# A change to a kernel

A Trainium2 kernel in Tile. Each change is traced through the code before it is run; then its result is given, and at the end why.

## The inputs

From the reference program:

~~~python
D_MODEL = 1024
BATCH = 1
SEQ = 512
DEPTH = 1
HEAD_DIM = 64
NSA_HEADS = 8
NSA_KV_HEADS = 2
SWA_HEADS = 8
SWA_KV_HEADS = 2
N_HEADS = NSA_HEADS + SWA_HEADS
MIX_WIDTH = N_HEADS * HEAD_DIM
CMP_LEN = 32
CMP_STRIDE = 16
CMP_HIDDEN = 128
SEL_LEN = 64
N_SEL = 16
NSA_WINDOW = 512
NSA_Q_BLOCK = 64
SWA_WINDOW = 128
SWA_Q_BLOCK = 128
D_FF = 2816
CONV_W = 3
PLE_DIM = 256
RMS_EPS = 1e-6
NEG_INF = -1e30
FORCE_BONUS = 1e6
NSA_Q_W = NSA_HEADS * HEAD_DIM
NSA_KV_W = NSA_KV_HEADS * HEAD_DIM
NSA_GATE_W = 3 * NSA_HEADS
SWA_Q_W = SWA_HEADS * HEAD_DIM
SWA_KV_W = SWA_KV_HEADS * HEAD_DIM
IN_SPLITS = [NSA_Q_W] + [NSA_KV_W] * 6 + [NSA_GATE_W, SWA_Q_W, SWA_KV_W, SWA_KV_W]
IN_WIDTH = sum(IN_SPLITS)
IN_SPLIT_POINTS = [int(v) for v in np.cumsum(IN_SPLITS)[:-1]]
DEPTH_2 = 2
CHUNK = 64
N_META = 16
N_HEADS_A = 8
D_A = N_HEADS_A * HEAD_DIM
N_IDX_HEADS = 8
IDX_DIM = HEAD_DIM
TOPK_MAX = 256
POOL_WINDOWS = (2, 4, 8, 16)
N_POOL_GROUPS = len(POOL_WINDOWS)
Q_BLOCK = 128
def setup_inputs(seed=0):
    out = dict(first_inputs(seed))
    for name, value in second_inputs(seed + 1).items():
        if name != "x":
            out[name + "_2"] = value
    return out
def setup_inputs(seed=0):
    import zlib
    import numpy as np
    out = dict(_drawn_inputs(seed))
    spreads = {}
    factors = {'cmp_pe_k': 8.0,
     'cmp_pe_v': 5.604,
     'attn_post_g': 3.424,
     'mlp_pre_g': 3.224,
     'conv_b': 8.0,
     'mlp_post_g': 4.817,
     'meta_tokens_2': 4.492,
     'norm_gain_2': 3.274,
     'q_norm_gain_2': 8.0,
     'k_norm_gain_2': 8.0,
     'pool_b_2': 8.0}
    for name, (base, spread) in spreads.items():
        noise = np.random.default_rng([zlib.crc32(name.encode()), seed]).standard_normal(out[name].shape)
        drawn = base * np.exp(spread * noise) if base else spread * noise
        out[name] = jnp.asarray(drawn.astype(out[name].dtype))
    for name, factor in factors.items():
        out[name] = (out[name] * factor).astype(out[name].dtype)
    return out
~~~

## The kernel

This version passes the check below. Parts that the changes do not touch are left out, as marked.

~~~python
from contextlib import ExitStack
import numpy as np
import concourse.bass as bass
import concourse.tile as tile
from concourse import mybir
F32 = mybir.dt.float32
F32R = mybir.dt.float32r
BF16 = mybir.dt.bfloat16
AF = mybir.ActivationFunctionType
ALU = mybir.AluOpType
AX = mybir.AxisListType
PSUM = bass.MemoryType.PSUM
S = 512
D = 1024
META = 16
T = S + META
NQ = 4
DFF = 2816
HD = 64
EPS = 1e-6
BIG = 1e30
MARK = -3.0e38
K_TOP = 128
LAYERS = 2
WSLOT = 8 * 264
FAR = 1e33
NQT = 6
NCOPY = 2
NSUB = 4
SWA_AT = 3
SLOPE = [float(np.float32(2.0 ** (-(h + 1) / 2))) for h in range(16)]
TOK = [slice(16 + 128 * i, 144 + 128 * i) for i in range(NQ)]
ALL = slice(META, T)
def f32(ap):
    return ap.bitcast(F32)
class Kernel:
    def __init__(self, nc, tc, a, out, dbg=None):
        self.nc, self.tc, self.a, self.out, self.dbg = nc, tc, a, out, dbg or {}
    def dump(self, name, ap):
        if name in self.dbg:
            self.nc.sync.dma_start(self.dbg[name], ap)
    def wload(self, parts, ko, n, split=True):
        nc = self.nc
        raw = self.wraw.tile([128, WSLOT], F32, tag="raw", name="raw")
        rv = raw[:, : ko * n].rearrange("p (k n) -> p k n", k=ko)
        for dst, src in parts(rv):
            nc.sync.dma_start(dst, src)
        if not split:
            return rv
        h = self.wh.tile([128, WSLOT], F32R, tag="wh", name="wh")
        l = self.wl.tile([128, WSLOT], F32R, tag="wl", name="wl")
        hv, lv = h[:, : ko * n], l[:, : ko * n]
        for j, q in enumerate((NCOPY, NSUB)):
            for i in range(q):
                c = slice(ko * i // q * n, ko * (i + 1) // q * n)
                if c.stop == c.start:
                    continue
                if j == 0:
                    nc.scalar.copy(hv[:, c], raw[:, c])
# ... lines 60 to 62 left out
    def wcols(self, w, spans, r0=0, ko=8, step=None, **kw):
        n = sum(b - a for a, b in spans)
        step = step or ko
        def parts(rv):
            for k in range(0, ko, step):
# ... lines 68 to 73 left out
    def wheads(self, w, c0, n):
        def parts(rv):
            for g in range(2):
                yield (rv[g * 64 : g * 64 + 64, :, :],
                       w[g * 256 : g * 256 + 256, c0 : c0 + n].rearrange("(r p) n -> p r n", p=64))
        return parts
    def bmm(self, ps, xh, xl, tok, wh, wl, n0, n1, ko, first=True, last=True):
# ... lines 81 to 84 left out
    def amm(self, ps, wh, wl, wsl, xh, xl, cols, ko):
        for j, (w, x) in enumerate(((wh, xh), (wh, xl), (wl, xh))):
            for k in range(ko):
                for i, c in enumerate(cols):
                    self.nc.tensor.matmul(ps[i], lhsT=w[:, k][:, wsl], rhs=x[:, k, c], start=j == 0 and k == 0,
                                          stop=j == 2 and k == ko - 1)
    def rstd(self, ss, n, width, p=128, post=None):
# ... lines 92 to 100 left out
        ss = self.sm.tile([128, 1], F32, tag="ss", name="ss")
        nc.scalar.activation(junk, x, AF.Square, accum_out=ss[:p])
        return ss[:p]
    def bcast_row(self, src, pool=None, tag="tok"):
# ... lines 105 to 110 left out
        f, ps, left = {}, {}, {}
        for n, (c, tiles) in enumerate(order):
# ... lines 113 to 129 left out
        for k0 in (0, 4):
# ... lines 131 to 137 left out
        y = self.tok.tile([128, D], F32, tag="tok", name="xn")[:p]
# ... lines 139 to 141 left out
    def rows_T(self, dst, srcs, tile=None):
        nc = self.nc
        n = sum(s.shape[0] for s in srcs)
        t = tile or self.tok.tile([128, D], F32, tag="tok", name="rows")
# ... lines 146 to 149 left out
        ps = self.b1([128, 512], "psr")
        nc.tensor.transpose(ps[:, :n], t[:n, :128], self.ident[:n, :n])
        nc.vector.tensor_copy(dst, ps[:, :n])
    def run(self, upto=99):
        nc, tc, a = self.nc, self.tc, self.a
        with ExitStack() as ctx:
# ... lines 156 to 163 left out
            self.ident = self.const.tile([128, 128], F32, name="ident")
# ... lines 165 to 173 left out
            with tc.tile_pool(name="xq", bufs=NQT) as self.xq:
# ... lines 175 to 187 left out
            self.xm = self.tok.tile([128, D], F32, tag="tok", name="xmeta")[:16]
# ... lines 189 to 204 left out
    def attn1(self, upto):
        nc, tc, a = self.nc, self.tc, self.a
        p1, xq = self.ps1, self.xq
        hTh, hTl = self.hTh, self.hTl
        with tc.tile_pool(name="a1", bufs=1) as ap, tc.tile_pool(name="a1k", bufs=1) as kp, \
                tc.tile_pool(name="a1p", bufs=8) as pp, tc.tile_pool(name="a1t", bufs=2) as ptp, \
                tc.tile_pool(name="a1ps1", bufs=1, space=PSUM) as ps1:
            self.b1 = lambda shape, name: ps1.tile(shape, F32, tag="pt", name=name, bufs=2)
# ... lines 213 to 219 left out
            w_kv = lambda c0, gc: self.wcols(w_in, [(c0, c0 + 256)] + ([(1280 + gc, 1288 + gc)] if gc is not None else []),
                                             step=4 if c0 in (768, 1024) else None)
# ... lines 222 to 227 left out
            self.b1 = lambda shape, name: p1.tile(shape, F32, tag="b1", name=name, bufs=1)
# ... lines 229 to 239 left out
            nc.vector.tensor_scalar(nsink, sink, -1.0, None, op0=ALU.mult)
            row0 = ap.tile([128, 8], F32, name="row0")
            nc.scalar.dma_start(row0, a["c_row0"])
            def project(c0, gc=None):
                wh, wl = pre.pop(c0, None) or w_kv(c0, gc)
                n = 256 if gc is None else 264
                if n <= 256:
                    for j in range(2):
                        ps = p1.tile([128, 2, 256], F32, tag="pj", name="psp", bufs=2)
                        for t in range(2):
                            i = 2 * j + t
                            self.bmm(ps[:, t, :n], hTh, hTl, TOK[i], wh, wl, 0, n, 8)
                        yield (2 * j, 2, ps[:, :, :n])
                else:
                    for i in range(4):
                        ps = p1.tile([128, 512], F32, tag="pj", name="psp", bufs=2)
                        self.bmm(ps[:, :n], hTh, hTl, TOK[i], wh, wl, 0, n, 8)
                        nc.scalar.activation(gates[:, i, gc : gc + 8], ps[:, 256:264], AF.Tanh, scale=0.5)
                        yield (i, 1, ps[:, :256].rearrange("p (o n) -> p o n", o=1))
            def dup(t, i, c, ps):
                v = ps.rearrange("p c (g d) -> p c g d", g=2)
                for ci in range(c):
                    nc.scalar.copy(t[:, i + ci, :, 0, :], v[:, ci])
                    nc.vector.tensor_copy(t[:, i + ci, :, 1, :], v[:, ci])
            def k_split(t, name):
                res = []
                K = kp.tile([128, 2, 2, S], F32R, tag="K", name=name, bufs=3)
                for g in range(2):
                    ps = p1.tile([128, S], F32, tag="b1", bufs=1, name="pskt")
                    for i in range(NQ):
                        nc.tensor.transpose(ps[:, i * 128 : i * 128 + 128], t[:, i, g], self.ident)
                    kh, kl = K[:, g, 0], K[:, g, 1]
                    nc.scalar.copy(kh, ps)
                    nc.vector.tensor_sub(kl, ps, f32(kh))
                    res.append((kh, kl))
# ... lines 275 to 284 stand in the diff
                    for ci in range(c):
                        qs = self.tok.tile([128, 4, 2, HD], F32R, tag="tok", name="qs")
                        v = ps[:, ci].rearrange("p (h d) -> p h d", h=4)
                        qf = pp.tile([128, 4, HD], F32, tag="qf", name="qf", bufs=1)
                        nc.vector.tensor_mul(qf, v, slo[:, sc0 : sc0 + 4][:, :, None].to_broadcast([128, 4, HD]))
                        nc.scalar.copy(qs[:, :, 0, :], qf)
                        nc.vector.tensor_sub(qs[:, :, 1, :], qf, f32(qs[:, :, 0, :]))
                        pt = p1.tile([128, 4, 128], F32, tag="b1", bufs=1, name="psqt")
                        for h in range(4):
                            nc.tensor.transpose(pt[:, h], f32(qs[:, h]), self.ident)
                        nc.scalar.copy(QT[i + ci][:, base : base + 4], pt)
            gates = ap.tile([128, NQ, 24], F32, name="gates")
            K_slc, V_slc = kv(768, 0, "s")
            K_win, V_win = kv(1024, 8, "w")
            QT = [xq.tile([128, 8, 128], F32R, tag="QT", name="QT", bufs=NQT) for _ in range(NQ)]
            q_proj(0, 0, QT, 8, 16)
            q_proj(256, 4, QT, 12)
            td = [self.tok.tile([128, NQ, 2, 2, HD], F32, tag="tok", name=f"zd{j}") for j in range(2)]
# ... lines 303 to 305 left out
            nc.vector.tensor_scalar(gates, gates, 0.5, 0.5, op0=ALU.mult, op1=ALU.add)
            cmpr = []
            w1s = self.big.tile([128, 8 * T], F32, tag="big16", name="w1")
            w1 = [w1s[:, j * 2048 : (j + 1) * 2048].rearrange("p (k n) -> p k n", k=16) for j in range(2)]
            for j, nm in enumerate("kv"):
                nc.sync.dma_start(w1[j], a[f"cmp_w1_{nm}"][0].rearrange("(k p) n -> p k n", p=128))
            P_ = lambda name: pp.tile([128, S], F32, tag="P", name=name)
            def compress():
                for j, nm in enumerate("kv"):
                    pe2 = self.sm.tile([128, 16], F32, tag="pe2", name="pe2")
                    self.rows_T(pe2, [a[f"cmp_pe_{nm}"][0].rearrange("(j s) d -> j (s d)", s=2)], P_("rows"))
                    fl = self.tok.tile([128, 16, 2, 31], F32, tag="tok", name="fl")
                    for g in range(2):
                        z = P_("z")
                        ps = p1.tile([128, S], F32, tag="b1", bufs=1, name="psz")
                        for i in range(NQ):
                            nc.tensor.transpose(ps[:, i * 128 : i * 128 + 128], td[j][:, i, g], self.ident)
                        nc.scalar.copy(z[0:64], ps[0:64])
                        nc.vector.tensor_copy(z[64:128, 0 : S - 1], ps[64:128, 1:S])
                        for jh in range(2):
                            src = z[:, 16 * jh : 16 * jh + 496].rearrange("p (n s) -> p s n", s=16)[:, 0:16:2, :]
                            nc.vector.tensor_add(fl[:, 8 * jh : 8 * jh + 8, g, :], src,
                                                 pe2[:, 8 * jh : 8 * jh + 8][:, :, None].to_broadcast([128, 8, 31]))
                    ph = p1.tile([128, 64], F32, tag="b1", bufs=1, name="psh")
# ... lines 330 to 334 left out
                    nc.scalar.copy(x, ph[:, :62])
                    nc.vector.tensor_mul(u, x, x)
                    nc.vector.tensor_scalar(u, u, 0.044715, 1.0, op0=ALU.mult, op1=ALU.add)
                    nc.vector.tensor_mul(u, u, x)
                    nc.scalar.activation(u, u, AF.Tanh, scale=float(np.sqrt(2.0 / np.pi)))
                    hid = ap.tile([128, 2, 32], F32, name=f"hid{nm}")
                    nc.vector.memset(hid, 0.0)
                    nc.vector.scalar_tensor_tensor(hid[:, :, 0:31], u.rearrange("p (g n) -> p g n", g=2), 1.0,
                                                   x.rearrange("p (g n) -> p g n", g=2), op0=ALU.add, op1=ALU.mult)
                    w2 = ap.tile([128, 2, HD], F32, name=f"w2{nm}")
                    for r in range(2):
                        nc.scalar.dma_start(w2[:, r], a[f"cmp_w2_{nm}"][0])
                    nc.vector.tensor_scalar(w2, w2, 0.5, None, op0=ALU.mult)
                    pk = p1.tile([128, 128], F32, tag="b1", bufs=1, name="pskc")
                    if nm == "k":
                        nc.tensor.matmul(pk[:, 0:64], lhsT=w2.rearrange("p r d -> p (r d)"), rhs=hid.rearrange("p g n -> p (g n)"),
                                         start=True, stop=True)
                        ch = ap.tile([128, 2, 32], F32R, name="kch")
                        cl = ap.tile([128, 2, 32], F32R, name="kcl")
                        src = pk[:, 0:64].rearrange("p (g n) -> p g n", g=2)
                        nc.scalar.copy(ch, src)
                        nc.vector.tensor_sub(cl, src, f32(ch))
                        cmpr.extend([ch, cl])
# ... lines 358 to 365 stand in the diff
            KV = [*kv(1816, None, "x")]
            oN = self.big.tile([128, 8 * T], F32R, tag="big16", name="oN")
            self.oT = [[oN[:, k * 4 * S : (k + 1) * 4 * S].rearrange("p (r t) -> p r t", r=4) for k in range(2)]]
            QS = []
            def swa_proj():
                QS.extend(xq.tile([128, 8, 128], F32R, tag="QT", name="QS", bufs=NQT) for _ in range(NQ))
                q_proj(1304, 0, QS, 0)
                q_proj(1560, 4, QS, 4)
                self.oT.append([t_[:, :4, ALL] for t_ in (hTh, hTl)])
            def scores(ps, qt, K, cols):
# ... lines 376 to 401 stand in the diff
                u.P = []
                u.sum = self.sm.tile([128, 4], F32, tag="sum", name="sum")
                u.nm = self.sm.tile([128, 4], F32, tag="nm4", name="nm")
                for r in range(4):
                    h = 4 * u.g + r
                    ps = ps1.tile([128, S], F32, tag="ss", name="pss", bufs=2)
                    scores(ps[:, :n], QT_[u.i][:, h], K[u.g], slice(k0, k0 + n))
                    p_ = pp.tile([128, S], F32, tag="P", name="P")
                    nm = u.nm[:, r : r + 1]
                    nc.vector.tensor_tensor_reduce(p_[:, :n], ps[:, :n], table, slopes[h], init(h),
                                                   op0=ALU.add, op1=ALU.min, accum_out=nm)
                    nc.scalar.activation(p_[:, :n], p_[:, :n], AF.Exp, bias=nm, scale=-1.0, accum_out=u.sum[:, r : r + 1])
# ... lines 414 to 420 stand in the diff
                u = Unit()
                u.g, u.i = g, i
                n = 128 * (i + 1)
                def first():
                    K = (K_slc, K_win)[b]
                    soft(u, QT, K, n, 0, tab[:, S - n :], SLOPE[8:], lambda h: 3e38)
                    u.fac = self.sm.tile([128, 4], F32, tag="fac", name="fac")
                    nc.vector.reciprocal(u.fac, u.sum)
                    nc.vector.tensor_mul(u.fac, u.fac, gate(i, g, 1 + b))
                    scale(u, n)
                def second():
                    if b == 0:
# ... lines 433 to 442 stand in the diff
            def cmp_unit(i):
                def first():
                    kch, kcl = cmpr[:2]
                    pc = ps1.tile([128, 8, 32], F32, tag="pt", name="psc", bufs=2)
                    for h in range(8):
# ... lines 448 to 450 left out
                    sc = pp.tile([128, 8, 32], F32, tag="sc", name="sc", bufs=1)
                    nc.vector.tensor_add(sc, pc, tabc[:, i][:, None, :].to_broadcast([128, 8, 32]))
                    nc.vector.tensor_mul(sc, sc, slo[:, 24:32][:, :, None].to_broadcast([128, 8, 32]))
                    mc = self.sm.tile([128, 8], F32, tag="mc", name="mc")
                    nc.vector.tensor_reduce(mc, sc, axis=AX.X, op=ALU.min)
                    nc.vector.tensor_sub(sc, sc, mc[:, :, None].to_broadcast([128, 8, 32]))
                    nc.scalar.activation(sc, sc, AF.Exp, scale=-1.0)
                    fc = self.sm.tile([128, 8], F32, tag="fc", name="fc")
                    nc.vector.tensor_reduce(fc, sc, axis=AX.X, op=ALU.add)
# ... lines 460 to 463 left out
                    nc.vector.tensor_mul(sc, sc, fc[:, :, None].to_broadcast([128, 8, 32]))
                    cmps[i] = sc
                return first, None
            def swa_unit(i, g):
                u = Unit()
                u.g, u.i = g, i
                k0 = max(0, i - 1) * 128
                n = (i + 1) * 128 - k0
                def first():
                    soft(u, QS, KV[0], n, k0, tabs[:, 256 - n :], SLOPE, lambda h: nsink[:, h : h + 1])
                    es = self.sm.tile([128, 4], F32, tag="es", name="es")
                    nc.vector.tensor_add(es, sink[:, 4 * g : 4 * g + 4], u.nm)
                    nc.scalar.activation(es, es, AF.Exp)
                    nc.vector.tensor_add(es, es, u.sum)
                    u.fac = self.sm.tile([128, 4], F32, tag="fac", name="fac")
                    nc.vector.reciprocal(u.fac, es)
# ... lines 480 to 486 stand in the diff
            for i in range(NQ):
                n4 = [nsa_unit(i, g, b) for g in range(2) for b in range(2)]
                units += n4[:1] + [cmp_unit(i)] + n4[1:]
            for i in range(NQ):
                units += [swa_unit(i, g) for g in range(2)]
            behind = []
            for j, (first, second) in enumerate(units):
# ... lines 494 to 496 left out
                if second is not None:
                    behind.append(second)
                    if len(behind) > 1:
                        behind.pop(0)()
            for second in behind:
                second()
            if upto > 1:
                self.w_o(kp)
# ... lines 505 to 507 left out
    def w_o(self, kp):
        nc, a = self.nc, self.a
        w = a["w_o"][0]
        mixs = [kp.tile([128, 2, D], F32, tag="K", name="mix", bufs=3) for _ in range(2)]
        mix = [mixs[i // 2][:, i % 2] for i in range(NQ)]
        self.x = [self.xq.tile([128, D], F32, tag="QT", name="x1") for _ in range(NQ)]
        gpost = self.bcast_row(a["attn_post_g"][0], self.xq, "QT")
        gpre = self.bcast_row(a["mlp_pre_g"][0], self.xq, "QT")
        for i in range(NQ):
            nc.sync.dma_start(self.x[i], a["x"][0, i * 128 : i * 128 + 128, :])
        def mms(c):
            def parts(rv):
# ... lines 520 to 524 left out
            wh, wl = self.wload(parts, 8, 256)
            def f(ps, i):
                for b, (oh, ol) in enumerate(self.oT):
                    self.bmm(ps, oh, ol, slice(i * 128, i * 128 + 128), wh[:, 4 * b :], wl[:, 4 * b :], 0, 256, 4,
                             first=b == 0, last=b == 1)
# ... lines 530 to 540 left out
        junk = self.tok.tile([128, D], F32, tag="tok", name="junk")
# ... lines 542 to 544 left out
    def mlp(self):
# ... lines 546 to 549 left out
        with tc.tile_pool(name="mlp", bufs=1) as mp, tc.tile_pool(name="mlpt", bufs=2) as tp:
# ... lines 551 to 570 left out
            def down(ms, first, last):
                n = len(ms)
                def mms(c):
                    wh, wl = self.wcols(wd, [(c * 256, c * 256 + 256)], r0=ms[0] * 128, ko=n)
                    def f(ps, i):
                        t = slice(i * 128, i * 128 + 128)
                        for j, (p, w) in enumerate(((0, wh), (1, wh), (0, wl))):
                            for k, m in enumerate(ms):
                                nc.tensor.matmul(ps, lhsT=act[m][p][:, t], rhs=w[:, k], start=j == 0 and k == 0,
                                                 stop=j == 2 and k == n - 1)
                    return f
                def evac(i, pair, ps, done):
                    dst = y[i][:, pair * 512 : pair * 512 + 512]
# ... lines 584 to 608 left out
            pt = self.tok.tile([128, NQ, 256], F32, tag="tok", name="pt")
            nc.scalar.dma_start(pt, a["p"][0, 0].rearrange("(i p) n -> p i n", p=128))
            pTh = self.xq.tile([128, 2, S], F32R, tag="QT", name="pTh")
            pTl = self.tok.tile([128, 2, S], F32R, tag="tok", name="pTl")
# ... lines 613 to 619 left out
            wh, wl = self.wcols(a["w_ple"][0], [(0, D)], ko=2)
# ... lines 621 to 628 left out
            def mms(c):
                wh, wl = self.wcols(a["w_ple_gate"][0], [(c * 256, c * 256 + 256)])
# ... lines 631 to 641 left out
        def f(i):
            i -= i % 2
            t = self.A([128, 2, 2, 256], name)
            return {i: t[:, 0], i + 1: t[:, 1]}
        return f
    def layer(self, l):
# ... lines 648 to 650 left out
        with tc.tile_pool(name="ly", bufs=1) as lp, tc.tile_pool(name="lyp", bufs=2) as pp, \
                ExitStack():
            A, tr = self.A, self.b1
            ss = lambda name: self.ps1.tile([128, 512], F32, tag="b1", name=name, bufs=1)
            Ob = lambda name: self.ps3.tile([128, 512], F32, tag="O", name=name, bufs=1)
# ... lines 656 to 658 left out
            for g, nm in ((gq, "q"), (gk, "k")):
                src = a[f"{nm}_norm_gain_2"][l]
# ... lines 661 to 684 left out
            kvi = self.tok.tile([128, 5, 200], F32, tag="tok", name="kvi")
            wh, wl = self.wcols(w_in, [(512, 640), (2688, 2760)])
# ... lines 687 to 695 left out
            def keys(c0, norm, name):
                kd = self.tok.tile([128, 5, 2, HD], F32, tag="tok", name="kd")
                for j in range(5):
                    p = 128 if j else 16
                    src = kvi[:p, j : j + 1, c0 : c0 + HD]
# ... lines 701 to 706 left out
                kt = (lp.tile([128, 2, T], F32R, name=name) if norm else
                      self.tok.tile([128, 2, T], F32R, tag="tok", name=name))
# ... lines 709 to 719 left out
            def queries(c0, h0, QT, att, meta):
                wh, wl = self.wcols(w_in, [(c0, c0 + 256)])
                for j in range(0 if meta else 1, 5):
# ... lines 723 to 733 left out
                    qs = pp.tile([128, 4, 2, HD], F32R, tag="qs", name="qs", bufs=1)[:p]
                    nc.scalar.copy(qs[:, :, 0], qf)
                    nc.gpsimd.tensor_sub(qs[:, :, 1], qf, f32(qs[:, :, 0]))
                    pt = tr([128, 4, 128], "psqt")
# ... lines 738 to 740 left out
            def new_QT(meta):
                return [lp.tile([128, 8, 16], F32R, name="QTm") if meta else None] + \
                    [lp.tile([128, 8, 128], F32R, tag="QT", name="QT", bufs=4) for _ in range(NQ)]
# ... lines 744 to 755 left out
            full = not last
            c0 = 0 if full else 16
            W = T - c0
            v2 = (lambda v: v.rearrange("p (b n) -> p b n", b=2)) if full else (lambda v: v)
            H1 = [slice(0, 264), slice(264, 528)] if full else [slice(0, 512)]
            HT = [slice(c0 + s.start, c0 + s.stop) for s in H1]
            def a_tile(full, name="psa"):
                t = A([128, 2, 512], name)
                if full:
                    return [t[:, 0, :264], t[:, 1, :264]], t[:, :, :264]
                return [t[:, 0]], t[:, 0]
            def a_proj(spans, wsl, full, cb):
                wh, wl = self.wcols(w_in, spans)
                for j, s in enumerate(wsl):
                    ps, view = a_tile(full)
                    self.amm(ps, wh, wl, s, hTh, hTl, [slice(0, 264), slice(264, 528)] if full else [slice(16, T)], 8)
                    cb(j, view)
            ftile = lambda name: pp.tile([128, T], F32, tag="f", name=name, bufs=3)
            two = [slice(0, 128), slice(128, 256)]
            wvs = lp.tile([128, NQ, 8], F32, name="wvs")
            nc.gpsimd.tensor_scalar(wvs, kvi[:, 1:5, 192:200], 8.0 ** -0.5 * 64.0 ** -0.5, None, op0=ALU.mult)
            nk = [META + 128 * (i + 1) for i in range(NQ)]
            scs = {}
            def index(i):
                n = nk[i]
                wv = wvs[:, i]
                sc = lp.tile([128, n], F32, name=f"sc{i}")
                for h in range(8):
                    rl = pp.tile([128, T], F32, tag="P", name="rl", bufs=6)[:, :n]
                    for j, (ps, c) in enumerate(key_scores(QI[1 + i][:, h], kidx, n, ss if h % 2 else Ob)):
                        nc.scalar.activation(rl[:, c], ps, AF.Relu)
                    if h == 0:
                        nc.vector.tensor_scalar(sc, rl, wv[:, 0:1], None, op0=ALU.mult)
# ... lines 789 to 798 stand in the diff
            def pooled(half):
                def ub(j, ps):
                    g = 2 * half + j
                    w = 2 << g
                    u = ftile("u")
                    nc.scalar.copy(u.rearrange("p (b n) -> p b n", b=2), ps)
                    cur = u
                    for st in range(g + 1):
                        sh = 1 << st
                        nxt = ftile("ws")
                        nc.gpsimd.tensor_copy(nxt[:, 0:sh], cur[:, 0:sh])
                        nc.vector.tensor_add(nxt[:, sh:], cur[:, sh:], cur[:, : T - sh])
                        cur = nxt
                    pf = nxt
                    e = w - 1 if full else META
                    nc.vector.scalar_tensor_tensor(pf[:, e:], cur[:, e:], 1.0 / w, u[:, e:], op0=ALU.mult, op1=ALU.subtract)
                    if full:
                        nc.vector.tensor_mul(pf[:, :e], cur[:, :e], self.rc[:, :e])
                        nc.vector.tensor_sub(pf[:, :e], pf[:, :e], u[:, :e])
                    nc.scalar.copy(pooh[:, g, c0:], pf[:, c0:])
                    nc.gpsimd.tensor_sub(pool_[:, g, c0:], pf[:, c0:], f32(pooh[:, g, c0:]))
                a_proj([(1152 + 256 * half, 1408 + 256 * half)], two, True, ub)
            sga = lp.tile([128, 4, T], F32, name="sga")
            def gate(half):
                def ga(j, ps):
                    r = 2 * half + j
                    t = ftile("t")
                    nc.scalar.activation(v2(t[:, :W]), ps, AF.Tanh, scale=0.5)
                    nc.vector.scalar_tensor_tensor(v2(sga[:, r, c0:]), v2(t[:, :W]), 1.0, ps, op0=ALU.add, op1=ALU.mult)
                b0 = 640 + half * 128
                a_proj([(b0, b0 + 64), (b0 + 256, b0 + 320), (b0 + 64, b0 + 128), (b0 + 320, b0 + 384)], two, full, ga)
            pbs = lp.tile([128, 8], F32, name="pbs")
            self.rows_T(pbs, [a["pool_b_2"][l].rearrange("(m p) -> m p", p=128), a["pool_scale_2"][l].rearrange("(m p) -> m p", p=128)])
            bgh = lp.tile([128, 4, T], F32R, tag="mixh", name="bgh")
            bgl = lp.tile([128, 4, T], F32R, tag="mixl", name="bgl")
# ... lines 834 to 836 left out
            def gpool(half):
                def gb(j, ps):
# ... lines 839 to 841 left out
                    for lhs, rhs, st, sp in ((pwh, pooh, True, False), (pwh, pool_, False, False), (pwl, pooh, False, True)):
                        for b, hs in enumerate(HT):
                            mm(mp_[b], lhsT=lhs[:, g], rhs=rhs[:, g, hs], start=st, stop=sp)
                    t = ftile("t")
                    nc.scalar.activation(v2(t[:, :W]), ps, AF.Tanh, scale=0.5)
                    nc.vector.scalar_tensor_tensor(v2(t[:, :W]), v2(t[:, :W]), 1.0, ps, op0=ALU.add, op1=ALU.mult)
                    m = ftile("m")
                    nc.vector.tensor_scalar(v2(m[:, :W]), mv, pbs[:, g : g + 1], pbs[:, 4 + g : 5 + g], op0=ALU.add, op1=ALU.mult)
                    nc.vector.scalar_tensor_tensor(t[:, :W], t[:, :W], 0.5, m[:, :W], op0=ALU.mult, op1=ALU.mult)
                    nc.scalar.copy(bgh[:, g, c0:], t[:, :W])
                    nc.gpsimd.tensor_sub(bgl[:, g, c0:], t[:, :W], f32(bgh[:, g, c0:]))
                a_proj([(1664 + 256 * half, 1920 + 256 * half)], two, full, gb)
            nbias = {}
            def select(i):
                n, sc = nk[i], scs[i]
                nc.vector.memset(sc[0:64, n - 64 : n], -BIG)
                for _ in range(K_TOP // 8):
                    m8 = self.sm.tile([128, 8], F32, tag="m8", name="m8")
                    nc.vector.max(m8, sc)
                    nc.vector.match_replace(sc, m8, sc, MARK)
                nb = lp.tile([128, n], BF16, name=f"nb{i}")
                nc.vector.tensor_scalar(nb, sc, MARK, BIG, op0=ALU.not_equal, op1=ALU.mult)
                nc.vector.memset(nb[0:64, n - 64 : n], BIG)
                nbias[i] = nb
            for i in range(NQ):
                index(i)
# ... lines 868 to 870 left out
            queries(0, 0, QA, True, not last)
            select(1)
            queries(256, 4, QA, True, not last)
            select(2)
            gpool(0)
# ... lines 876 to 883 stand in the diff
                for h in range(8):
                    for part in range(2):
                        nc.tensor.matmul(ps[:, h], lhsT=f32(QT[:, h]), rhs=f32(katt[part][:, 0:16]), start=part == 0, stop=part == 1)
                P = pp.tile([128, 8, 16], F32, tag="pm", name="pmm")[:16]
                mc = self.sm.tile([128, 8], F32, tag="mc", name="mc")[:16]
                nc.vector.tensor_reduce(mc, ps, axis=AX.X, op=ALU.min)
                nc.vector.tensor_sub(P, ps, mc[:, :, None].to_broadcast([16, 8, 16]))
                nc.scalar.activation(P, P, AF.Exp, scale=-1.0)
                nc.vector.tensor_reduce(mc, P, axis=AX.X, op=ALU.add)
                nc.vector.reciprocal(mc, mc)
                nc.vector.tensor_mul(P, P, mc[:, :, None].to_broadcast([16, 8, 16]))
# ... lines 895 to 904 stand in the diff
            def att_unit(i, g):
                n = nk[i]
                P = {}
                pm = pp.tile([128, 4, 16], F32, tag="pm", name="pm")
                O = []
                def score(r):
                    nm = self.sm.tile([128, 2], F32, tag="nm2", name="nm")
                    sum_ = self.sm.tile([128, 1], F32, tag="sum1", name="sum")
                    p_ = pp.tile([128, T], F32, tag="P", name="P", bufs=6)[:, :n]
                    m = 3e38
                    for j, (ps, c) in enumerate(key_scores(QA[1 + i][:, 4 * g + r], katt, n, ss)):
                        nc.vector.tensor_tensor_reduce(p_[:, c], ps, nbias[i][:, c], 1.0, m,
                                                       op0=ALU.add, op1=ALU.min, accum_out=nm[:, j : j + 1])
                        m = nm[:, j : j + 1]
                    nc.scalar.activation(p_, p_, AF.Exp, bias=m, scale=-1.0, accum_out=sum_)
                    nc.vector.reciprocal(sum_, sum_)
# ... lines 921 to 948 stand in the diff
                att_meta()
            behind = []
# ... lines 951 to 961 stand in the diff
                def both(rv):
                    yield rv[:, 0:8], w_in[:, spans : spans + 128].rearrange("(k p) n -> p k n", p=128)
                    yield from parts(rv[:, 8:12])
                wh, wl = self.wload(both, 12, 128)
                one = slice(0, 128)
                ps, view = a_tile(full)
                self.amm(ps, wh, wl, one, hTh, hTl, HT, 8)
                t = ftile("t")
                nc.scalar.activation(v2(t[:, :W]), view, AF.Tanh, scale=0.5)
                yp, yv = a_tile(full, name)
                self.amm(yp, wh[:, 8:], wl[:, 8:], one, xh, xl, HT, 4)
                cb(t, yv)
            zb = self.big.tile([128, 8 * T], F32, tag="big16", name="zb").rearrange("p (m t) -> p m t", m=8)
            for m in range(8):
                def yb(t, yv):
                    nc.vector.scalar_tensor_tensor(v2(zb[:, m, c0:]), v2(t[:, :W]), 1.0, yv, op0=ALU.add, op1=ALU.mult)
                cc = slice(m * 128, m * 128 + 128)
                branch(m, 3784 + m * 128, lambda rv: [(rv, a["w_branch_b_2"][l][:, cc].rearrange("(k p) n -> p k n", p=128))],
                       bgh, bgl, "psyb", yb)
            ath = lp.tile([128, 4, T], F32R, tag="mixh", name="ath")
            atl = lp.tile([128, 4, T], F32R, tag="mixl", name="atl")
            for r in range(4):
                nc.scalar.copy(ath[:, r, c0:], sga[:, r, c0:])
                nc.gpsimd.tensor_sub(atl[:, r, c0:], sga[:, r, c0:], f32(ath[:, r, c0:]))
            for m in range(8):
                def ya(t, yv):
                    nc.vector.scalar_tensor_tensor(v2(t[:, :W]), v2(t[:, :W]), 1.0, yv, op0=ALU.add, op1=ALU.mult)
                    nc.vector.tensor_add(zb[:, m, c0:], zb[:, m, c0:], t[:, :W])
                branch(m, 2760 + m * 128, self.wheads(a["w_branch_a_2"][l], m * 128, 128), ath, atl, "psya", ya)
            for m in range(8):
                nc.scalar.activation(hTh[:, m, c0:], zb[:, m, c0:], AF.Copy, scale=0.5)
                nc.vector.scalar_tensor_tensor(hTl[:, m, c0:], zb[:, m, c0:], 0.5, f32(hTh[:, m, c0:]), op0=ALU.mult, op1=ALU.subtract)
            self.x = self.new_x()
            for i in range(NQ):
                nc.sync.dma_start(self.x[i], xd[:, i])
            if full:
                self.xm = self.tok.tile([128, D], F32, tag="tok", name="xmeta")[:16]
                nc.scalar.dma_start(self.xm, a["meta_tokens_2"])
            metas = {}
            def mms(c):
                wh, wl = self.wcols(a["w_out_2"][l], [(c * 256, c * 256 + 256)])
                if full:
                    if c % 2 == 0:
                        metas[c // 2] = tr([128, 512], "psom")
                    ps = metas[c // 2]
                    self.bmm(ps[:, c % 2 * 256 : c % 2 * 256 + 256], hTh, hTl, toks[0], wh, wl, 0, 256, 8)
                    if c % 2:
                        cc = slice(c // 2 * 512, c // 2 * 512 + 512)
                        nc.vector.tensor_add(self.xm[:, cc], self.xm[:, cc], ps[:16])
                return lambda ps, i: self.bmm(ps, hTh, hTl, TOK[i], wh, wl, 0, 256, 8)
            def evac(i, pair, ps, done):
                cc = slice(pair * 512, pair * 512 + 512)
# ... lines 1014 to 1018 left out
def constants():
# ... lines 1020 to 1026 left out
    t = np.arange(512, dtype=f).reshape(4, 128).T[:, :, None]
# ... lines 1028 to 1068 left out
~~~

## The check

Each version is built for the chip and then run in the instruction-level simulator with its race detector on. The run must end, and the outputs must be finite and agree with the reference within bounds. A version can fail by a data race, a semaphore race, a deadlock, NaN or inf, wrong values, a read of memory that it has not written, or a refusal by the build. The simulator fills memory that was never written with NaN and refuses most reads of bytes that still belong to an earlier tile. Tile gives a tile its slot at its first write; tiles of one tag take their slots in the order in which the code first writes them, while other ready work may be reordered; a deadlock over slots is found when the kernel is built.

## Change 1, to the kernel above

~~~diff
--- before.py
+++ after.py
@@ -275,10 +275,12 @@
                 return res
             def kv(c0, gc, name):
                 t = self.tok.tile([128, NQ, 2, 2, HD], F32, tag="tok", name="kdup")
-                v = kp.tile([128, NQ, 128], F32, name=f"{name}v")
+                v = kp.tile([128, NQ, 2, 2, HD], F32R, name=f"{name}v")
                 for i, c, ps in project(c0, gc):
                     dup(t, i, c, ps[:, :, 0:128])
-                    nc.scalar.copy(v[:, i : i + c], ps[:, :, 128:256])
+                    src = ps[:, :, 128:256].rearrange("p c (g d) -> p c g d", g=2)
+                    nc.scalar.copy(v[:, i : i + c, :, 0], src)
+                    nc.vector.tensor_sub(v[:, i : i + c, :, 1], src, f32(v[:, i : i + c, :, 0]))
                 return k_split(t, name), v
             def q_proj(c0, base, QT, sc0, gc=None):
                 for i, c, ps in project(c0, gc):
@@ -358,8 +360,10 @@
                     else:
                         for g in range(2):
                             nc.tensor.matmul(pk[:32, g * 64 : g * 64 + 64], lhsT=hid[:, g], rhs=w2[:, 0], start=True, stop=True)
-                        vc = ap.tile([128, 1, 128], F32, name="vc")[:32]
-                        nc.scalar.copy(vc, pk[:32, None, 0:128])
+                        vc = ap.tile([128, 1, 2, 2, HD], F32R, name="vc")[:32]
+                        src = pk[:32].rearrange("p (g d) -> p g d", g=2)
+                        nc.scalar.copy(vc[:, 0, :, 0], src)
+                        nc.vector.tensor_sub(vc[:, 0, :, 1], src, f32(vc[:, 0, :, 0]))
                         cmpr.append(vc)
             compress()
             self.dump("gates", gates)
@@ -376,26 +380,28 @@
                 kh, kl = K
                 nc.tensor.matmul(ps, lhsT=qt, rhs=kh[:, cols], start=True, stop=False)
                 nc.tensor.matmul(ps, lhsT=qt, rhs=kl[:, cols], start=False, stop=True)
-            def pv(O, P, V, blocks, state, w=128):
-                for bi, (c, kt) in enumerate(blocks):
+            def pv(O, g, P, V, blocks, state, w=128):
+                for c, kt in blocks:
                     pt = ps1.tile([128, 4, 128], F32, tag="pt", name="pspt", bufs=2)
                     for r in range(4):
                         nc.tensor.transpose(pt[:w, r], P[r][:, c * 128 : c * 128 + w], self.ident)
-                    t = ptp.tile([128, 4, 128], F32, tag="t", name="t", bufs=4)[:w]
-                    self.flip += 1
-                    if self.flip % 3:
-                        nc.scalar.copy(t, pt[:w])
-                    else:
-                        nc.vector.tensor_copy(t, pt[:w])
+                    t = self.tok.tile([128, 2, 4, 128], F32R, tag="tok", name="t")[:w]
+                    nc.scalar.copy(t[:, 0], pt[:w])
+                    nc.vector.tensor_sub(t[:, 1], pt[:w], f32(t[:, 0]))
                     state[0] -= 1
-                    nc.tensor.matmul(O, lhsT=V[:, kt], rhs=t, start=state[1], stop=state[0] == 0)
-                    state[1] = False
+                    for k in range(2):
+                        nc.tensor.matmul(O, lhsT=V[:, kt, g].rearrange("p a d -> p (a d)"), rhs=t[:, k], start=state[1],
+                                         stop=state[0] == 0 and k == 1)
+                        state[1] = False
             def o_evac(O, g, base, i):
                 c = slice(i * 128, i * 128 + 128)
-                s_ = slice(g * 64, g * 64 + 64)
+                s_, o_ = slice(g * 64, g * 64 + 64), slice(64 - g * 64, 128 - g * 64)
                 oh, ol = self.oT[base]
-                nc.scalar.copy(oh[s_, :, c], O[s_])
-                nc.vector.tensor_sub(ol[s_, :, c], O[s_], f32(oh[s_, :, c]))
+                t = ptp.tile([128, 4, 128], F32, tag="os", name="osum")[s_]
+                nc.scalar.copy(t, O[o_])
+                nc.vector.tensor_add(t, t, O[s_])
+                nc.scalar.copy(oh[s_, :, c], t)
+                nc.gpsimd.tensor_sub(ol[s_, :, c], t, f32(oh[s_, :, c]))
             class Unit:
                 pass
             def soft(u, QT_, K, n, k0, table, slopes, init):
@@ -414,7 +420,7 @@
                     u.P.append(p_)
             def scale(u, n):
                 for r in range(4):
-                    nc.vector.tensor_scalar(u.P[r][:, :n], u.P[r][:, :n], u.fac[:, r : r + 1], None, op0=ALU.mult)
+                    nc.gpsimd.tensor_mul(u.P[r][:, :n], u.P[r][:, :n], u.fac[:, r : r + 1].to_broadcast([128, n]))
             gate = lambda i, g, b: gates[:, i].rearrange("p (h b) -> p h b", b=3)[:, 4 * g : 4 * g + 4, b]
             groups = {}
             def nsa_unit(i, g, b):
@@ -433,10 +439,10 @@
                         O = ps1.tile([128, 4, 128], F32, tag="O", name="psO", bufs=1)
                         groups[i, g] = (O, [2 * (i + 1) + 1, True])
                     O, state = groups[i, g]
-                    pv(O, u.P, (V_slc, V_win)[b], [(c, c) for c in range(i + 1)], state)
+                    pv(O, g, u.P, (V_slc, V_win)[b], [(c, c) for c in range(i + 1)], state)
                     if b == 1:
                         sc = cmps[i]
-                        pv(O, [sc[:, 4 * g + r] for r in range(4)], cmpr[2], [(0, 0)], state, 32)
+                        pv(O, g, [sc[:, 4 * g + r] for r in range(4)], cmpr[2], [(0, 0)], state, 32)
                         o_evac(O, g, 0, i)
                 return first, second
             cmps = {}
@@ -480,7 +486,7 @@
                     scale(u, n)
                 def second():
                     O = ps1.tile([128, 4, 128], F32, tag="O", name="psO", bufs=1)
-                    pv(O, u.P, KV[1], [(c, k0 // 128 + c) for c in range(n // 128)], [n // 128, True])
+                    pv(O, g, u.P, KV[1], [(c, k0 // 128 + c) for c in range(n // 128)], [n // 128, True])
                     o_evac(O, g, 1, i)
                 return first, second
             units = []
@@ -789,10 +795,10 @@
                     else:
                         nc.vector.scalar_tensor_tensor(sc, rl, wv[:, h : h + 1], sc, op0=ALU.mult, op1=ALU.add)
                 scs[i] = sc
-            v = lp.tile([128, 5, 128], F32, name="v")
-            for r in range(2):
-                nc.gpsimd.tensor_copy(v[:16, 0, r * 64 : r * 64 + 64], kvi[:16, 0, 64:128])
-                nc.gpsimd.tensor_copy(v[:, 1:5, r * 64 : r * 64 + 64], kvi[:, 1:5, 64:128])
+            v = lp.tile([128, 5, 128], F32R, name="v")
+            for w, js in ((16, slice(0, 1)), (128, slice(1, 5))):
+                nc.gpsimd.tensor_copy(v[:w, js, 0:64], kvi[:w, js, 64:128])
+                nc.gpsimd.tensor_sub(v[:w, js, 64:128], kvi[:w, js, 64:128], f32(v[:w, js, 0:64]))
             katt = keys(0, True, "ka")
             poo = self.big.tile([128, 8 * T], F32R, tag="big16", name="poo")
             pooh, pool_ = [poo[:, k * 4 * T : (k + 1) * 4 * T].rearrange("p (g t) -> p g t", g=4) for k in range(2)]
@@ -876,8 +882,17 @@
             select(3)
             gpool(1)
             def gated(O, g, cols):
-                s_ = slice(g * 64, g * 64 + 64)
-                nc.vector.scalar_tensor_tensor(sga[s_, :, cols], O[s_], 0.5, sga[s_, :, cols], op0=ALU.mult, op1=ALU.mult)
+                s_, o_ = slice(g * 64, g * 64 + 64), slice(64 - g * 64, 128 - g * 64)
+                t = pp.tile([128, 4, 128], F32, tag="qs", name="osum", bufs=1)[s_, :, : cols.stop - cols.start]
+                nc.scalar.activation(t, O[o_], AF.Copy, scale=0.5)
+                nc.vector.scalar_tensor_tensor(t, O[s_], 0.5, t, op0=ALU.mult, op1=ALU.add)
+                nc.gpsimd.tensor_mul(sga[s_, :, cols], sga[s_, :, cols], t)
+            def turned(pt, w, k=512):
+                th = pp.tile([128, 512], F32R, tag="t", name="th")[:w, :k]
+                tl = pp.tile([128, T], F32R, tag="f", name="tl", bufs=3)[:w, :k]
+                nc.scalar.copy(th, pt)
+                nc.vector.tensor_sub(tl, pt, f32(th))
+                return th, tl
             def att_meta():
                 QT = QA[0]
                 ps = tr([128, 512], "psm")[:16, :128].rearrange("p (h k) -> p h k", h=8)
@@ -895,10 +910,12 @@
                 pt = tr([128, 512], "psmt")[:16, :128]
                 for h in range(8):
                     nc.tensor.transpose(pt[:, h * 16 : h * 16 + 16], P[:, h], self.ident[:16, :16])
-                PT = pp.tile([128, 128], F32, tag="pm", name="pmt")[:16]
-                nc.vector.tensor_copy(PT, pt)
+                PT = pp.tile([128, 2, 128], F32R, tag="pmt", name="pmt", bufs=1)[:16]
+                nc.scalar.copy(PT[:, 0], pt)
+                nc.vector.tensor_sub(PT[:, 1], pt, f32(PT[:, 0]))
                 O = tr([128, 512], "psmo")[:, :128]
-                nc.tensor.matmul(O, lhsT=v[:16, 0], rhs=PT, start=True, stop=True)
+                for k in range(2):
+                    nc.tensor.matmul(O, lhsT=v[:16, 0], rhs=PT[:, k], start=k == 0, stop=k == 1)
                 Ov = O.rearrange("p (g r q) -> p g r q", g=2, r=4)
                 for g in range(2):
                     gated(Ov[:, g], g, slice(0, 16))
@@ -921,28 +938,29 @@
                     nc.vector.tensor_scalar(pm[:, r], p_[:, 0:16], sum_, None, op0=ALU.mult)
                     nc.vector.tensor_scalar(p_[:, 16:], p_[:, 16:], sum_, None, op0=ALU.mult)
                     P[r] = p_
-                def pv(srcs, v0, dst, w, st, sp):
-                    pt = tr([128, 4, 128], "pspt")
-                    k = len(srcs)
-                    for j, src in enumerate(srcs):
-                        nc.tensor.transpose(pt[:w, j], src, self.ident)
-                    t = pp.tile([128, 4, 128], F32, tag="t", name="t")
-                    self.flip += 1
-                    if self.flip % 3:
-                        nc.scalar.copy(t[:w, :k], pt[:w, :k])
-                    else:
-                        nc.vector.tensor_copy(t[:w, :k], pt[:w, :k])
-                    if v0 == 0:
-                        nc.tensor.matmul(dst, lhsT=v[:w, 0], rhs=t[:w], start=st, stop=sp)
-                    else:
-                        for j in range(k):
-                            nc.tensor.matmul(dst, lhsT=v[:, 1 + j], rhs=t[:, j], start=st and j == 0, stop=sp)
                 def value(r):
                     if r == 0:
                         O.append(Ob("psO").rearrange("p (r q) -> p r q", r=4))
-                    pv([P[r][:, 16 + 128 * j : 144 + 128 * j] for j in range(i + 1)], 1, O[0][:, r], 128, r == 0, False)
+                    for j0 in range(0, i + 1, 2):
+                        js = range(j0, min(j0 + 2, i + 1))
+                        k = 256 * len(js)
+                        pt = tr([128, 512], "pspt")
+                        for b, j in enumerate(js):
+                            for h in range(2):
+                                nc.tensor.transpose(pt[:, 256 * b + 128 * h : 256 * b + 128 * h + 128],
+                                                    P[r + h][:, 16 + 128 * j : 144 + 128 * j], self.ident)
+                        parts = turned(pt[:, :k], 128, k)
+                        for b, j in enumerate(js):
+                            for t in parts:
+                                nc.tensor.matmul(O[0][:, r : r + 2].rearrange("p r q -> p (r q)"), lhsT=v[:, 1 + j],
+                                                 rhs=t[:, 256 * b : 256 * b + 256], start=r == 0 and j == 0 and t is parts[0],
+                                                 stop=False)
                 def finish():
-                    pv([pm[:, r] for r in range(4)], 0, O[0], 16, False, True)
+                    pt = tr([128, 512], "pspt")
+                    for r in range(4):
+                        nc.tensor.transpose(pt[:16, 128 * r : 128 * r + 128], pm[:, r], self.ident)
+                    for k, t in enumerate(turned(pt[:16], 16)):
+                        nc.tensor.matmul(O[0].rearrange("p r q -> p (r q)"), lhsT=v[:16, 0], rhs=t, start=False, stop=k == 1)
                     gated(O[0], g, slice(16 + 128 * i, 144 + 128 * i))
                 return score, value, finish
             if full:
@@ -951,11 +969,12 @@
             for i in range(NQ):
                 for g in range(2):
                     score, value, finish = att_unit(i, g)
-                    for r in range(4):
+                    for r in (0, 2):
                         score(r)
+                        score(r + 1)
                         for f in behind:
                             f()
-                        behind = [lambda r=r, value=value: value(r)] + ([finish] if r == 3 else [])
+                        behind = [lambda r=r, value=value: value(r)] + ([finish] if r else [])
             for f in behind:
                 f()
             def branch(m, spans, parts, xh, xl, name, cb):
~~~

### Trace

**1. Hunks, in order.**
- `kv`: `v` becomes F32R `[128, NQ, 2, 2, HD]` (group, high/low, dim), 2048 to 4096 bytes.
- `vc`: F32R `[128, 1, 2, 2, HD]`, cut to 32 rows, 512 to 1024 bytes.
- `pv` gains `g`. Its SBUF copy `t` moves to `self.tok` tag "tok" as a high/low pair, and each block takes two matmuls.
- `o_evac`: adds the two partition halves of `O` through `osum`, tag "os" in `ptp`.
- `scale`: moves to GpSimd.
- Three `pv` calls get `g`.
- Layer `v`: F32R, high in columns 0:64 and low in 64:128.
- `gated`: adds halves through tag "qs".
- `turned` is new, with tags "t" and "f".
- `att_meta`: `PT` is a pair under a new tag "pmt".
- `value`/`finish`: head pairs and paired blocks.
- Driver loop: steps over r = 0, 2.

**2. `kv` shapes.** With `gc=None`, `project` yields (0, 2, ps) and (2, 2, ps), with ps `[128,2,256]`; `src` is `[128,2,2,64]`. `v[:, 0:2, :, 0]` is also `[128,2,2,64]`. With gc set, four yields have c = 1 and a ps of `[128,1,256]`, so the shapes again agree. Are three free dimensions too many for the subtraction? The Trainium skill gives the two-tensor layout as three 3-D patterns and takes partitions separately from dim 0, so c, g, d fit. There is one PSUM input and one SBUF input, which the PSUM rule permits. The low half reads `f32(v[..., 0])`, written on the line before. All i = 0..3 are covered.

**3. `vc`.** `pk[:32]` is `[32,128]`, and both 64-column halves are written by the g loop just above. `src` is `[32,2,64]` and `vc[:, 0, :, 0]` is `[32,2,64]`. Both parts are filled before `cmpr.append(vc)`.

**4. `pv` arithmetic.** `V[:, kt, g]` is `[128,2,64]`, flattened to 128 columns: high then low. So `O[0:64]` collects high V and `O[64:128]` low V, each against `t[:,0]` and `t[:,1]`. The sum of the halves is (vh+vl)(th+tl), the full product. `rhs=t[:, k]` is `[128,4,128]`, 512 columns, one bank.

**5. `pv` flags.** i=0, g=0: state = [3, True]. The b=0 block gives state[0]=2; k=0 has start=True, and k=1 has start=False because `state[1] = False` now sits inside the k loop. b=1 gives 1, with no stop. The compressed block gives 0, and stop comes only at k=1. i=3: 2·4+1 = 9 blocks, 4+4+1. For SWA at i=2, k0=128 and n=256, so two blocks from state [2, True]. The start matmul covers all 512 columns and 128 partitions, so no stale bits are met.

**6. w = 32.** `pt[:32, r]` receives the transpose of `[128,32]`. `t[:32]` is fully written, and `V = vc[:32]` contracts over 32 rows. No unwritten row is read.

**7. Can `t` in "tok" jam?** A `[128, D]` F32 tile of that tag takes 4096 bytes; `t` is 2·4·128·4 = 4096, so it fits. The tile is written by ScalarE, then VectorE, read by two matmuls and released. Its release depends on `O`, not on a later "tok" tile. `td` and `fl` are read inside `compress()`, before any unit. The buffer count of `tok` is in an unprinted line, but two `td` tiles and `fl` already coexist in it. `swa_proj`'s `qs` tiles also leave by transposes that wait on no later `t`. No printed cycle appears.

**8. `o_evac`.** g=0: s_=0:64, o_=64:128; `t[0:64]` = O[64:128], then plus O[0:64]. g=1: s_=64:128, o_=0:64, likewise. ScalarE's read of `O` and VectorE's are tied through `t`, so they cannot meet on the bank. GpSimd's subtraction touches only SBUF: `ol`, `t`, `oh`. `osum` is 2048 bytes × 2 buffers.

**9. `scale`.** `u.fac[:, r:r+1].to_broadcast([128, n])` agrees with `[128, n]`; `fac` is complete after the gate product, or after `nc.vector.reciprocal(u.fac, es)`. All operands are SBUF. PE transposes of P follow as tracked dependencies.

**10. Layer `v`.** w=16 fills `v[:16, 0]`; w=128 fills `v[:, 1:5]`. Matmuls read `v[:16, 0]` and `v[:, 1+j]` only. Does consecutive GpSimd work expose stale bytes across cores? The subtraction reads the same partitions the copy wrote, hence the same core; Tile also tracks the dependency. The high half now comes from a GpSimd copy into F32R; if that rounded less, the subtraction would still take what was stored. How the simulator treats that conversion is not printed, and the kernel already writes F32R on GpSimd (`qs[:, :, 1]`).

**11. `value` loops.** i=0: j0=0, js=[0], k=256; two transposes fill pt columns 0:256, and `turned(pt[:, :256],128,256)` matches. i=2: js=[0,1] with k=512, then [2] with k=256. i=3: [0,1], [2,3]. The rhs slice 256b:256b+256 holds heads r, r+1 and lands in `O[:, r:r+2]`, 256 columns. start is True only at r=0, j=0, high part. It clears the whole bank's bits, so r=2's first matmul finds clear bits at columns 256:512 and overwrites, as the Trainium skill says of later groups sharing a bank on disjoint columns. Its low part then adds. `finish` adds over all 512 and stops.

**12. Driver.** score(0), score(1) of the next unit come before the older value(2) and finish. Live P tiles: two old plus two new = 4 of 6. `pm` has default two buffers; the old one is read by finish while the next one is being written, so two suffice. value(0) reads P[0], P[1], both scored. `Ob` has one buffer: finish and `gated` of the old unit precede the next unit's value(0).

**13. `gated`, `turned`, `att_meta`.** `osum` is 2048 bytes like `qs`, whose users ended with `queries`. `Ov[:, g]` is `[128,4,16]`, and t is cut to 16 columns. Copy with scale 0.5 plus 0.5·O gives half the sum, the old factor. `tl` (2048 bytes) fits the T·4 = 2112-byte "f" slot; the `pooled`, `gate` and `gpool` tiles of that tag are first written earlier in the code. `PT[:, k]` is `[16,128]`, both parts written.

**14. Space.** attn1: +6144 (three v) +512 (vc) −8192 (old "t") +4096 ("os") = +2560 bytes. Layer: "pmt" +1024. Pool totals lie in unprinted lines, so no total can be formed; growth is small.

**15. Weighing.** No fault was found. The riskiest new access is `t` in the shared "tok" slots, closed by the two matmuls `rhs=t[:, k]` that release it; after it comes the r=2 accumulation, closed by the single `start=r == 0 and j == 0 and t is parts[0]`. Remaining doubt is the unseen space and the GpSimd F32R copy. The forecast is that the version passes.

Verdict before the run: it passes the check (chance of passing: 80 in 100).

### Result

The version deadlocked.

~~~text
DeadlockException: Deadlock detected!
Tile P_1750 (needed by I-1751, InstCustomDveAnt from kernel.py::417) is waiting for a slot of tag 'P' (without tag= or offset=, a tile's tag is its name) of pool 'a1p' (bufs=8); all of that tag's slots are held by P_1648, P_1654, P_1660, P_1666, P_1706, P_1712, P_1718, P_1724.
Tile pss_1759 (needed by I-1760, InstMatmult from kernel.py::381) is waiting for a slot of tag 'ss' of pool 'a1ps1' (bufs=2); all of that tag's slots are held by pss_1747, pss_1753.
Tile psqt_1555 (needed by I-1556, InstMatmult from kernel.py::296) is waiting for a slot of tag 'b1' of pool 'ps1' (bufs=1); all of that tag's slots are held by psqt_1485.
Tile pspt_1735 (needed by I-1736, InstMatmult from kernel.py::387) is waiting for a slot of tag 'pt' of pool 'a1ps1' (bufs=2); all of that tag's slots are held by pspt_1676, pspt_1686.
Tile wh_3330 (needed by I-3332, InstTensorCopy from kernel.py::59) is waiting for a slot of tag 'wh' (without tag= or offset=, a tile's tag is its name) of pool 'wh' (bufs=2); all of that tag's slots are held by wh_3204, wh_3267.
Tile QS_1338 (needed by I-1490, InstTensorCopy from kernel.py::297) is waiting for a slot of tag 'QT' of pool 'xq' (bufs=6); all of that tag's slots are held by QS_1335, QS_1336, QS_1337, QT_518, QT_519, QT_520.
Tile qs_1632 (needed by I-1635, InstTensorCopy from kernel.py::292) is waiting for a slot of tag 'tok' of pool 'tok' (bufs=3); all of that tag's slots are held by qs_1550, qs_1561, qs_1621.
Tile raw_3559 (needed by I-3560, InstDMACopy from kernel.py::47) is waiting for a slot of tag 'raw' (without tag= or offset=, a tile's tag is its name) of pool 'wraw' (bufs=2); all of that tag's slots are held by raw_3325, raw_3388.
If the tiles on a line above must be live at the same time, raise bufs= for their tag or give some of them another tag.
  line 1084, in kernel: with tile.TileContext(nc, schedule_with_timeline_sim=True) as tc:
~~~

## Trying a fix

`swa_proj` likely runs ahead of `first` of unit `SWA_AT`, 3. Its fourth tile QS_1338 needs the slot of QT_518, read last by unit 9 (i=1). Meanwhile psqt_1485 holds "b1", psqt_1555 waits, and three qs tiles hold "tok". The change's `t = self.tok.tile(` queues each later `t` behind qs_1632, so pspt_1676 and pspt_1686 stay held, pspt_1735 waits, and eight P tiles stay live. P_1750, of unit 5, waits; QT_518 cannot go: a cycle. A private tag for `t` let units overtake the stalled projection. A repair must have QT[0] and QT[1] fully read before `QS`: unit 10 is the first such place and takes no space, while another `t` tag costs at least 4096 bytes. The layer's "f", "qs" and "P" users need only earlier releases.

~~~diff
--- before.py
+++ after.py
@@ -28,5 +28,5 @@
 NCOPY = 2
 NSUB = 4
-SWA_AT = 3
+SWA_AT = 10
 SLOPE = [float(np.float32(2.0 ** (-(h + 1) / 2))) for h in range(16)]
 TOK = [slice(16 + 128 * i, 144 + 128 * i) for i in range(NQ)]
~~~

At unit 10 two spare "QT" slots and those of QT[0] and QT[1] serve all four `QS` tiles, so each qs tile can leave "tok" without a later `t`. SWA units start at 20, after the projection. No bytes are added. The risk lies in the left-out use of `SWA_AT`, though the message's order of P and pspt tiles agrees with it, and in faults the deadlock hid: values, or the r=2 accumulation in the layer. A pass is likelier than not. Chance of passing: 77 in 100.

The patched version passed the check.

The run confirms that the slot cycle is gone for the check; the patched version was not run on a chip. The patch cures the fault and gives up the projection's early place among the NSA units. "unit 10 is the first such place" rests on the left-out loop lines. "A repair must have" is too strong: by the printed cycle, a separate tag for `t` in `ptp` would also break it, at a cost in space; that repair was not run.

## Why change 1 failed

The deciding rule is that tiles of one tag are first written in code order, so a stalled tile holds back every later tile of its tag, whatever its own operands. Before the change, `t = ptp.tile([128, 4, 128], F32, tag="t", name="t", bufs=4)` kept `pv` out of that queue: units could run ahead of the waiting projection and free its `QT` slot.

On a chip. The build stops while the instructions are being ordered, so no program exists and nothing reaches a chip.

The trace in hindsight. Step 7 failed. It asked the right question, then closed it with "`swa_proj`'s `qs` tiles also leave by transposes that wait on no later `t`". The chain was followed one link only: the transposes write `pt` in tag "b1", which is emptied by `nc.scalar.copy(QT[i + ci][:, base : base + 4], pt)`.

That target was not checked for a slot. Four `QT` and four `QS` tiles share `bufs=NQT`, which is 6, so the fourth `QS` waits for units that themselves need `t`. `SWA_AT = 3` hinted that the projection sits among the NSA units, and the passing run with `SWA_AT = 10` bears that out.

Step 7 also argued from the release of `t` and not from how `t` gets its slot. Step 15 named this very access as riskiest and closed it by its readers alone. The sizes in step 14 hold when recounted, and `t` does fit a "tok" slot.

To carry over. When a tile moves into a tag shared with another producer, follow that producer's slots through every tag until they are freed, and check that no link needs a moved tile that the code first writes later than the stalled one; a need for an earlier one is harmless here, as the run with `SWA_AT = 10` shows. Here that meant "tok", "b1", "QT", "ss", "P" and "pt".
